# A change to a kernel

A Trainium2 kernel in raw Bass. Each change is traced through the code before it is run; then its result is given, and at the end why.

## The inputs

From the reference program:

~~~python
D_MODEL = 1024
BATCH = 1
SEQ = 256
DEPTH = 1
CHUNK = 64
N_META = 16
SB_BLOCK = 128
HEAD_DIM = 64
SB_HEADS = D_MODEL // 128
RW_HEADS = D_MODEL // 128
C_SB = SB_HEADS * HEAD_DIM
C_RW = RW_HEADS * HEAD_DIM
W_LORA = 64
A_LORA = 64
V_LORA = 32
G_LORA = 160
RW_COLS = 3 * C_RW + W_LORA + A_LORA + G_LORA
IN_COLS = 3 * C_SB + RW_COLS + 2 * D_MODEL
FFN_HIDDEN = ((8 * D_MODEL // 3 + 255) // 256) * 256
RMS_EPS = 1e-6
GN_EPS = 64e-5
DEPTH_2 = 2
N_MIX_HEADS = D_MODEL // HEAD_DIM
A_Q_HEADS = N_MIX_HEADS // 2
A_KV_HEADS = 2
B_Q_HEADS = N_MIX_HEADS - A_Q_HEADS
B_KV_HEADS = 2
MIX_WIDTH = (A_Q_HEADS + B_Q_HEADS) * HEAD_DIM
QA_W = A_Q_HEADS * HEAD_DIM
KVA_W = A_KV_HEADS * HEAD_DIM
QB_W = B_Q_HEADS * HEAD_DIM
KVB_W = B_KV_HEADS * HEAD_DIM
IN_WIDTH = QA_W + 2 * KVA_W + QB_W + 2 * KVB_W
SPLITS = [QA_W, QA_W + KVA_W, QA_W + 2 * KVA_W, QA_W + 2 * KVA_W + QB_W,
          QA_W + 2 * KVA_W + QB_W + KVB_W]
BLOCK = 128
WINDOW = 128
GRID_W = 64
def setup_inputs(seed=0):
    out = dict(first_inputs(seed))
    for name, value in second_inputs(seed + 1).items():
        if name != "x":
            out[name + "_2"] = value
    return out
def setup_inputs(seed=0):
    import zlib
    import numpy as np
    out = dict(_drawn_inputs(seed))
    spreads = {}
    factors = {'w_up': 3.917,
     'a0': 4.467,
     'k_k': 3.899,
     'k_a': 2.988,
     'ln_x_w': 3.396,
     'ln_x_b': 3.059,
     'qn_g_2': 8.0,
     'kn_g_2': 8.0,
     'sink_2': 8.0,
     'gn_a_g_2': 6.753,
     'gn_b_g_2': 7.287,
     'peer_u_2': 2.932}
    for name, (base, spread) in spreads.items():
        noise = np.random.default_rng([zlib.crc32(name.encode()), seed]).standard_normal(out[name].shape)
        drawn = base * np.exp(spread * noise) if base else spread * noise
        out[name] = __import__('jax').numpy.asarray(drawn.astype(out[name].dtype))
    for name, factor in factors.items():
        out[name] = (out[name] * factor).astype(out[name].dtype)
    return out
~~~

## The kernel

This version passes the check below. Parts that the changes do not touch are left out, as marked.

~~~python
from contextlib import ExitStack
import numpy as np
import concourse.bass as bass
from concourse import mybir
F32 = mybir.dt.float32
U32 = mybir.dt.uint32
F32R = mybir.dt.float32r
BF = mybir.dt.bfloat16
ALU = mybir.AluOpType
ACT = mybir.ActivationFunctionType
AXX = mybir.AxisListType.X
NT = 272
NQ = 256
# ... lines 14 to 20 left out
BLK = [(0, 16), (16, 128), (144, 128)]
# ... lines 22 to 39 left out
def constants():
# ... lines 41 to 58 left out
    lv = []
# ... lines 60 to 79 left out
        self.sem, self.n, self.at = {}, {}, {}
        self.make = None
    def up(self, key, *steps, by=1):
        if self.make and key not in self.sem:
            self.sem[key] = self.make(key)
        self.n[key] = self.n.get(key, 0) + by
        for x in steps:
            assert self.make or x not in self.at, x
            assert not self.make or self.at[x] == (key, self.n[key]), x
            self.at[x] = (key, self.n[key])
        return self.sem.get(key), by
    def to(self, *step):
        assert not self.make or step in self.at, step
        return self.at.get(step, ("", 0))
# ... lines 94 to 98 left out
    def wait_ge(self, key, n):
        if self.s.make and n > self.past.get(key, 0):
            self.past[key] = n
            if key not in self.s.sem:
                self.s.sem[key] = self.s.make(key)
            self.e.wait_ge(self.s.sem[key], n)
# ... lines 105 to 109 left out
    both, pool, dve = ("dve", "pool"), ("pool", "pool"), ("dve", "dve")
    def add(name, src, cut=True, dims=None, low=both):
# ... lines 112 to 148 left out
    def take(self, *name):
        u = self.m.units[self.i]
        assert u.name == name, (u.name, name)
        self.i += 1
        return u
# ... lines 154 to 160 left out
        self.i, self.name, self.src, self.cut = i, name, src, cut
# ... lines 162 to 169 left out
        self.hi, self.lo, self.half = [], [], []
# ... lines 171 to 180 left out
class Memory:
    def __init__(self, T, PB, d, out, kept):
        self.T, self.PB, self.d, self.kept = T, PB, d, kept
        self.raw, self.hi, self.lo = T["raw"], T["hi"], T["lo"]
        arena, H, sm = T["arena"], T["H"], T["sm"]
        self.arena, self.H, self.sm, self.wk, self.cst, self.pk, self.bcs = arena, H, sm, T["wk"], T["cst"], T["pk"], T["bcs"]
        self.units = []
        g = 0
        for i, (name, src, cut, dims, low) in enumerate(stream(d)):
# ... lines 190 to 202 left out
        self.one = self.C("ident").bitcast(BF)
# ... lines 204 to 208 left out
        self.SW, self.AA, self.KK, self.RN, self.CUM, self.KM, self.RK = (v4(t) for t in self.TMP)
        self.ATf, self.BTf, self.KTf, self.RTf = (ar(i * T1, T1) for i in range(4))
        self.AT, self.BT, self.KT, self.RT = (v4(t) for t in (self.ATf, self.BTf, self.KTf, self.RTf))
# ... lines 212 to 221 left out
        self.SC = sm[:, 44:52].rearrange("p (f b) -> p f b", f=4)
        self.NN = ar(11584, 4608).rearrange("p (a i n) -> p a i n", a=3, i=3)
        self.GA = ar(7488, 4096).rearrange("p (g t) -> p g t", g=16)
        self.WM = [ar(29248, 768), ar(16192, 6144), ar(16192 + 6144, 6144)]
        self.Y0, self.UU = ar(30016, 512), ar(30528, 512)
        self.ST = ar(31040, 256).rearrange("p (f v) -> p f v", f=4)
        self.yt2, self.YC, self.YQ = ar(31296, 1024), ar(16192, 1024), ar(17216, 1024)
        self.YT, self.ycv = v4(self.yt2), v4(self.YC)
# ... lines 230 to 259 left out
        at = [16384]
        def take(n, dt=F32):
            v = ar(at[0], n)
            at[0] += n
            return v if dt is F32 else v.bitcast(dt)
# ... lines 265 to 275 left out
        self.QB = [take(256) for _ in range(2)]
        self.REP = [take(256) for _ in range(2)]
        self.CAND = [take(256) for _ in range(2)]
# ... lines 279 to 311 left out
    def mat(self, i, k):
        n = BLK[i][1]
        return self.WM[i][0:n, k * 8 * n:(k + 1) * 8 * n].rearrange("p (h t) -> p h t", h=8)
    def mask(self, nm, n, hs, off=0):
        return self.C(nm)[0:n, off:off + n].unsqueeze(1).to_broadcast([n, hs, n])
    def parity(self, mv, par):
        return mv.rearrange("p (f two) t -> p f two t", two=2)[:, :, par, :]
    def heads(self, psum, n):
        return psum[0:n, 0:4 * n].rearrange("p (f t) -> p f t", f=4)
ALL = slice(None)
T1 = 4 * NT
M, A, S = ALU.mult, ALU.add, ALU.subtract
HALVES = [(t, k) for k in range(2) for t in range(2)]
OUT = {(t, hf): 4 + 2 * t + hf for t in range(2) for hf in range(2)}
# ... lines 326 to 331 stand in the diff
PAR = [slice(0, 64), slice(64, 128)]
def tensor(e, s, m):
    w, units, PB = Waits(e, s), Units(m), m.PB
    free = {b: [] for b in range(8)}
    turn = [0]
    def bank():
        turn[0] = (turn[0] + 1) % 4
        return turn[0]
    def emptied(b):
        for step in free[b]:
            w.wait_ge(*s.to(*step))
    def mm(o, l, r, start, stop):
        return e.matmul(o, l, r, start=start, stop=stop)
# ... lines 345 to 351 left out
    def warm(b, n):
        emptied(b)
        for _ in range(n):
            mm(PB[b][:, 0:256], m.one[:, 0:128], m.one, True, True)
    def product(u, o, moving, ready, *steps):
        for c in range(8):
            g = u.g[c // 4]
            w.wait_ge(*s.to("lo", g))
            w.wait_ge(*s.to(*ready(c)))
            x = mm3(o, u.chunk(c), moving(c), c == 0, c == 7)
            if c == 3:
# ... lines 363 to 370 stand in the diff
    w.wait_ge(*s.to("ident"))
    warm(7, 40)
    for c in range(8):
        b = c % 4
        emptied(b)
        w.wait_ge(*s.to("xs"))
        for i, (o, n) in enumerate(BLK):
            x = tp(PB[b][:, o:o + n], m.xs[0:n, i, c * 128:(c + 1) * 128])
        x.then_inc(*s.up("xt_ps", ("xt_ps", c)))
        free[b] = [("xt", c)]
    def rw_tile(n):
        i, rows = RWS[n]
        b = projected(units.take("rw", i), rows, 0, ("rw_ps", n))
        free[b] = [("shift_in", n)]
    for n in range(9):
        rw_tile(n)
    for f in range(4):
        cs = slice(f * 128, (f + 1) * 128)
        for name, r, step in (("sw", PAR[0], "tanh"), ("aa", PAR[1], "rw")):
            b = bank()
            emptied(b)
            w.wait_ge(*s.to("lora"))
            w.wait_ge(*(s.to("tanh") if step == "tanh" else s.to("rw", 0)))
# ... lines 394 to 397 left out
    for f in range(4):
        b = projected(units.take("q", f), 128, 16, ("q_ps", f))
        free[b] = [("q", f)]
    for f in range(4):
        b = bank()
        emptied(b)
# ... lines 404 to 406 left out
        free[b] = [("kkn", f)]
    for f in range(4):
        b = projected(units.take("k", f), 128, 0, ("k_ps", f))
        free[b] = [("k", f)]
    for g in range(4):
        u = units.take("v", g)
        for k in range(2):
            c = 2 * g + k
            for b, o, n in VB:
                emptied(b)
                w.wait_ge(*s.to("lo", u.g[k]))
# ... lines 418 to 421 left out
        free[b] = [("vs", i)]
# ... lines 423 to 431 left out
        free[b] = [("zm", h)]
    def att_c(h):
        b = 3 + h % 3
        s0, s1, s2 = m.SPb[h][:, 0:256], m.SPb[h][:, 256:400], m.SPb[h][0:16, 400:416]
# ... lines 436 to 444 left out
        free[b] = [("c2", h)]
# ... lines 446 to 458 left out
    for f in range(4):
        b = bank()
        emptied(b)
        w.wait_ge(*s.to("pr"))
        mm(PB[b][:, 0:NT], m.C("bones"), m.RK[:, f, :], True, True).then_inc(*s.up("heads_ps", ("bv_ps", f)))
        free[b] = [("bv", f)]
    for f in range(4):
        b, cs = bank(), slice(f * 128, (f + 1) * 128)
        emptied(b)
# ... lines 468 to 471 left out
        free[b] = [("gt", f)]
    for a, src in enumerate((m.BT, m.KT, m.VR)):
        for i, (o, n) in enumerate(BLK):
            b = 4 + (a * 3 + i) % 2
            emptied(b)
# ... lines 477 to 491 left out
            att_y(h - 1)
    att_y(7)
    for b in (6, 7):
        free[b] = [("ysb", b)]
    def pair_products(name, i, lhs, rhs, banks):
        o, n = BLK[i]
        for par in range(2):
            b, r = banks[par], PAR[par]
            emptied(b)
            for f in range(4):
# ... lines 502 to 514 stand in the diff
        bk = (0, 1) if i == 1 else (2, 3)
        for q in range(2):
            emptied(bk[q])
            w.wait_ge(*s.to("n", i, lv))
            for k in range(4):
                h = 4 * q + k
                x = mm(PB[bk[q]][0:n, k * n:(k + 1) * n], m.mat(i, Nk)[:, h, :], m.mat(i, Xk)[:, h, :], True, True)
            x.then_inc(*s.up("blocks_ps", ("p_ps", i, lv, q)))
            free[bk[q]] = [("p", i, lv, q)]
        for q in range(2):
            b = 4 + q if i == 1 else 6 + q
            emptied(b)
            w.wait_ge(*s.to("p", i, lv, q))
            for k in range(4):
                h = 4 * q + k
                x = mm(PB[b][0:n, k * n:(k + 1) * n], m.mat(i, Pk)[:, h, :], m.mat(i, XTk)[:, h, :], True, True)
            x.then_inc(*s.up("blocks_ps", ("xt_up_ps", i, lv, q)))
            free[b] = [("xt_up", i, lv, q)]
            if not final:
                b2 = bk[q]
                emptied(b2)
                for k in range(4):
                    h = 4 * q + k
# ... lines 538 to 606 stand in the diff
        for k in range(2):
            x = mm(PB[b][:, k * 256:(k + 1) * 256], m.C("bones"), m.YT[:, 2 * (b - 4) + k, :], True, True)
# ... lines 609 to 616 stand in the diff
        for k in range(2):
            f = 2 * (b - 6) + k
# ... lines 619 to 627 stand in the diff
        for side, name in enumerate(("sbo", "rwo")):
            u = units.take(name, g)
            uv = u.raw.rearrange("p (k c n) -> p k c n", k=2, c=4)
            for k in range(2):
                b = bs[k]
                emptied(b)
                w.wait_ge(*s.to("raw", u.i))
                for c in range(4):
                    w.wait_ge(*(s.to("y", c) if side else s.to("ysb", 7)))
                    x = mm(PB[b][:, side * 256:side * 256 + 256], uv[:, k, c, :], (m.YSB, m.ycv)[side][:, c, :], c == 0, c == 3)
                x.then_inc(*s.up("part", ("side_ps", g, side, k)))
        free[bs[0]] = [("mixed", g, 1, 0)]
        free[bs[1]] = [("mixed", g, 1, 1)]
    def rows_product(take, lhsT, nk, ready, banks, name, late=None):
        for c in range(nk):
# ... lines 643 to 646 left out
            for hf in range(2):
                g = u.g[hf]
                for t in range(2):
                    b = banks[t, hf]
                    emptied(b)
                    w.wait_ge(*s.to("lo", g))
# ... lines 653 to 656 left out
                    elif c == nk - 1:
# ... lines 658 to 662 left out
    rows_product(lambda c: units.take("out", c), lambda c: m.pair(m.HT, ALL, c, ALL), 8, lambda c: ("mx", c), OUT, "out_ps")
    emptied_by(OUT, "h1")
    def turned(tag, src, ready, chunks, nb, low=True):
        for c in chunks:
            b = 4 - nb + c % nb
            emptied(b)
# ... lines 669 to 675 left out
    def ffn_in(j):
        b = j % 4
        for side in range(2):
            u = units.take("fin", 2 * j + side)
# ... lines 680 to 683 left out
        free[b] = [("up", j)]
    def ffn_out(j):
        u = units.take("fout", j)
        for hf in range(2):
            g = u.g[hf]
            for t in range(2):
                b = OUT[t, hf]
                emptied(b)
                w.wait_ge(*s.to("lo", g))
# ... lines 693 to 707 left out
    for l in range(2):
        turned(("in", l), m.Hv, lambda t, k: ("hn", 2 * l, t, k), range(8), 4, low=False)
        def project(i, g, b0):
            u = units.take("win", l, i, g)
            for k in range(2):
                c = 2 * g + k
                for t in range(2):
                    emptied(b0 + t)
                    w.wait_ge(*s.to("lo", u.g[k]))
# ... lines 717 to 842 left out
        for j in range(128):
            u = units.take("v", l, j)
            for hf in range(2):
                g = u.g[hf]
                for t in range(2):
                    b = OUT[t, hf]
                    emptied(b)
                    w.wait_ge(*s.to("lo", g))
# ... lines 851 to 861 left out
def scalar(e, s, m):
    w, units, PB, sm = Waits(e, s), Units(m), m.PB, m.sm
    def split_high(n):
        for u in units.ahead(n):
            for k in range(2):
# ... lines 867 to 870 left out
                e.copy(u.hi[k], u.half[k]).then_inc(*s.up("hi", ("hi", g)))
    def take(*name):
        u = units.take(*name)
        split_high(u.i + 1 + AHEAD)
    def fn(o, a, f, bias=None, scale=1.0, acc=None):
        kw = {"scale": scale}
        if bias is not None:
            kw["bias"] = bias
        if acc is not None:
            kw["accum_out"] = acc
        return e.activation(o, a, f, **kw)
    def root_table():
        w.wait_ge(*s.to("one"))
        fn(sm[:, 255:256], sm[:, 254:255], ACT.Sqrt).then_inc(*s.up("root_table"))
# ... lines 885 to 889 left out
    for i, (x, n) in enumerate(m.tok):
        if i:
            w.wait_ge(*s.now("squares"))
        fn(m.scr[0:n, :], x, ACT.Square, acc=sm[0:n, i:i + 1]).then_inc(*s.up("squares", ("sq0", i)))
    w.wait_ge(*s.to("ms0"))
    fn(sm[:, 8:11], sm[:, 4:7], ACT.Sqrt).then_inc(*s.up("roots", ("root0",)))
# ... lines 896 to 899 left out
    for c in range(8):
        w.wait_ge(*s.to("xt_ps", c))
        fn(m.XT[0][:, c, :], PB[c % 4][:, 0:NT], ACT.Copy, scale=m.K("norm_mix", c)).then_inc(*s.up("xt_hi", ("xt_hi", c)))
    at = [0]
    def bank():
        at[0] = (at[0] + 1) % 4
        return at[0]
    def rw_tile(n):
        i, rows = RWS[n]
# ... lines 909 to 912 left out
        e.copy(m.PBF[0:rows, k, 1:273], PB[b][0:rows, 0:NT]).then_inc(*s.up("shift_in", ("shift_in", n)))
# ... lines 914 to 916 left out
    fn(m.RW[0:64, 12, :], m.RW[0:64, 12, :], ACT.Tanh).then_inc(*s.up("loras", ("tanh",)))
    for n in range(5, 9):
        rw_tile(n)
    for f in range(4):
        for name, dst in (("sw", m.SW), ("aa", m.AA)):
# ... lines 922 to 924 left out
            fn(dst[:, f, :], PB[b][:, 0:NT], ACT.Sigmoid, bias=bias).then_inc(*s.up("loras", (name, f)))
    for n in range(9, 15):
        rw_tile(n)
    for f in range(4):
# ... lines 929 to 931 left out
        e.mul(m.qT[:, f, :], PB[b][:, 0:NQ], 0.125).then_inc(*s.up("qkv", ("q", f)))
    w.wait_ge(*s.to("cum"))
    fn(m.RTf, m.TMP[4], ACT.Exp).then_inc(*s.up("decays"))
    fn(m.ATf, m.TMP[0], ACT.Exp).then_inc(*s.up("decays"))
    fn(m.KTf, m.TMP[4], ACT.Exp, scale=-1.0).then_inc(*s.up("decays"))
    fn(m.EM, m.CM, ACT.Exp).then_inc(*s.up("decays", ("decay",)))
    for f in range(4):
        bank()
    for f in range(4):
        take("k", f)
        b = bank()
        w.wait_ge(*s.to("k_ps", f))
        e.copy(m.kT[:, f, 0:NT], PB[b][:, 0:NT]).then_inc(*s.up("qkv", ("k", f)))
        if f == 1:
            w.wait_ge(*s.to("kkn", 3))
            fn(m.TMP[3], m.TMP[5], ACT.Sqrt).then_inc(*s.up("roots", ("kk_root",)))
    for g in range(4):
        take("v", g)
    for i, (b, o, n) in enumerate(VB):
        w.wait_ge(*s.to("v_ps"))
        e.copy(m.vS[0:n, i, :], PB[b][0:n, :]).then_inc(*s.up("qkv", ("vs", i)))
    w.wait_ge(*s.to("rw", 13))
    fn(m.RW[:, 13, :], m.RW[:, 13, :], ACT.Sigmoid).then_inc(*s.up("loras", ("g1",)))
    w.wait_ge(*s.to("rw", 14))
    fn(m.RW[0:32, 14, :], m.RW[0:32, 14, :], ACT.Sigmoid).then_inc(*s.up("loras", ("g2",)))
    def att_e(h):
        w.wait_ge(*s.to("za", h))
        fn(m.SPb[h], m.SPb[h], ACT.Exp, scale=-1.0).then_inc(*s.up("sticks", ("ze", h)))
    def att_l(h):
        w.wait_ge(*s.to("ze", h))
        fn(m.SPb[h], m.SPb[h], ACT.Ln, bias=1.0).then_inc(*s.up("sticks", ("zl", h)))
    def att_p(h):
        w.wait_ge(*s.to("c1", h))
        fn(m.ZM[h][:, 0:400], m.ZM[h][:, 0:400], ACT.Exp).then_inc(*s.up("sticks", ("p1", h)))
        w.wait_ge(*s.to("c2", h))
        fn(m.ZM[h][0:16, 400:416], m.ZM[h][0:16, 400:416], ACT.Exp).then_inc(*s.up("sticks", ("p2", h)))
# ... lines 968 to 971 left out
    for f in range(4):
        bank()
    for f in range(4):
        b = bank()
        w.wait_ge(*s.to("gt_ps", f))
        e.copy(m.GT[:, f, :], PB[b][:, 0:256]).then_inc(*s.up("loras", ("gt", f)))
    for a in range(3):
        for i, (o, n) in enumerate(BLK):
            w.wait_ge(*s.to("nn_ps", a, i))
            e.copy(m.NN[0:n, a, i, :], PB[4 + (a * 3 + i) % 2][0:n, :]).then_inc(*s.up("rows", ("nn", a, i)))
    for h in range(4, 8):
        att_e(h)
        att_p(h - 4)
    for h in range(4, 8):
        att_l(h)
    for h in range(4, 8):
        att_p(h)
    for b in (6, 7):
# ... lines 990 to 1027 stand in the diff
            w.wait_ge(*s.to("sum", g, k))
            e.copy(m.HT[0][:, 2 * g + k, :], m.mt[k][:, 0:256]).then_inc(*s.up("mix_hi", ("mh", g, k)))
    for g in range(4):
        take("sbo", g)
        if g:
            take("rwo", g)
            mix(g - 1)
        else:
            take("rwo", g)
    mix(3)
    for c in range(8):
        take("out", c)
    def squares(n):
        root_table()
        for t, k in HALVES:
            cs = slice(k * 512, (k + 1) * 512)
            w.wait_ge(*s.to(f"h{n}", t, k))
            fn(m.XN[:, t, cs], m.Hv[:, t, cs], ACT.Square, acc=m.SQ[:, k, t:t + 1]).then_inc(*s.up("squares", (f"sq{n}", t, k)))
    def turned(tag, chunks, nb, gain=None):
        for c in chunks:
            p, h = PB[4 - nb + c % nb][:, 0:256], m.HT[0][:, c, :]
            w.wait_ge(*s.to("turn_ps", tag, c))
            x = e.copy(h, p) if gain is None else fn(h, p, ACT.Copy, scale=m.K(gain, c))
            x.then_inc(*s.up("turn_hi", ("turn_hi", tag, c)))
    def turned_biased(tag, gain, bias, prev):
        for c in range(8):
            p, h, ty = PB[c % 4][:, 0:256], m.HT[0][:, c, :], m.TY[c % 2]
            if c % 2:
# ... lines 1056 to 1058 left out
                elif prev:
                    w.wait_ge(*s.to("turn", prev, 7))
                fn(ty, p, ACT.Identity, scale=m.K(gain, c), bias=m.K(bias, c)).then_inc(*s.up("biased", ("biased", tag, c)))
            w.wait_ge(*s.to("biased", tag, c))
            e.copy(h, ty).then_inc(*s.up("turn_hi", ("turn_hi", tag, c)))
    squares(1)
    w.wait_ge(*s.to("ms1"))
    fn(sm[:, 64:66], sm[:, 62:64], ACT.Sqrt).then_inc(*s.up("roots", ("root1",)))
    turned("ffn", range(8), 4, "norm_ffn")
    def ffn_in(j):
# ... lines 1069 to 1073 left out
        fn(m.SG[j % 2], PB[j % 4][:, 0:256], ACT.Silu).then_inc(*s.up("silu", ("silu", j)))
# ... lines 1075 to 1077 left out
        e.copy(m.AC[j % 2][0], m.SG[j % 2]).then_inc(*s.up("act_hi", ("act_hi", j)))
# ... lines 1079 to 1085 left out
    fn(sm[:, 64:66], sm[:, 62:64], ACT.Sqrt).then_inc(*s.up("roots", ("root2",)))
    def norm_root(n):
        root_table()
        w.wait_ge(*s.to("var_eps", n))
        fn(sm[:, 102:104], sm[:, 100:102], ACT.Sqrt).then_inc(*s.up("roots", ("ln_root", n)))
    norm_root(0)
    for l in range(2):
# ... lines 1093 to 1098 left out
        for t in range(2):
# ... lines 1100 to 1102 left out
            fn(m.PJ[:, t, 0:512], PB[4 + t][:, :], ACT.Square).then_inc(*s.up("qkv2", ("pj", l, 0, t)))
# ... lines 1104 to 1106 left out
        fn(m.rs[:, :, 0:8], m.s2[:, :, 0:8], ACT.Sqrt).then_inc(*s.up("roots", ("q_root", l)))
# ... lines 1108 to 1115 left out
        fn(m.rs[:, :, 8:10], m.s2[:, :, 8:10], ACT.Sqrt).then_inc(*s.up("roots", ("k_root", l)))
        for t in range(2):
            w.wait_ge(*s.to("k_rope", l, t))
            e.copy(m.PJ[:, t, 640:768], PB[6 + t][:, 128:256]).then_inc(*s.up("qkv2", *([("va", l)] if t else [])))
        qb = [m.QP[:, t, 640:1152].rearrange("p (j k e) -> p k j e", j=4, k=2) for t in range(2)]
        for t in range(2):
            src = PB[6 + t][:, 256:512].rearrange("p (j e) -> p j e", j=4)
            e.copy(qb[t][:, 0, :, :], src).then_inc(*s.up("qkv2", ("pj", l, 1, t)))
        take("win", l, 2, 0)
        take("win", l, 2, 1)
        def second_group():
            for t in range(2):
                w.wait_ge(*s.to("pj_ps", l, 2, t))
                src = PB[4 + t][:, 0:256].rearrange("p (j e) -> p j e", j=4)
                e.copy(qb[t][:, 1, :, :], src).then_inc(*s.up("qkv2"))
                e.copy(m.QP[:, t, 1152:1280], PB[4 + t][:, 256:384]).then_inc(*s.up("qkv2", *([("qb", l)] if t else [])))
                e.copy(m.PJ[:, t, 1408:1536], PB[4 + t][:, 384:512]).then_inc(*s.up("qkv2", ("pj", l, 2, t), *([("vb", l)] if t else [])))
        def at_scores(h):
# ... lines 1134 to 1136 left out
            for t in range(2):
# ... lines 1138 to 1140 left out
                x = fn(m.PX[i][:, t * 256:(t + 1) * 256], sv[:, t, :], ACT.Exp, bias=m.nmx[:, h, t:t + 1],
                       scale=0.125 if g else m.rs[:, t, h:h + 1], acc=m.den[:, h, t:t + 1])
# ... lines 1143 to 1147 left out
        for h in range(18):
# ... lines 1149 to 1156 left out
            if 9 <= h <= 16:
                w.wait_ge(*s.to("pt_ps", l, h - 1))
                w.wait_ge(*s.to("pv_ps", l, h - 4))
                e.copy(m.PT[(h - 1) % 3], PB[2 + (h - 1) % 2][:, :]).then_inc(*s.up("soft", ("pt", l, h - 1)))
            if h == 15:
                w.wait_ge(*s.to("o_ms", l, 0))
                fn(m.s16[:, :, 0:8], m.v16[:, :, 0:8], ACT.Sqrt).then_inc(*s.up("roots", ("o_root", l, 0)))
# ... lines 1164 to 1166 left out
        fn(m.s16[:, :, 8:16], m.v16[:, :, 8:16], ACT.Sqrt).then_inc(*s.up("roots", ("o_root", l, 1)))
# ... lines 1168 to 1174 left out
        def scored(a):
            w.wait_ge(*s.to("key_ps", l, a))
            e.copy(m.SCO[:, a, :], PB[2 + a % 2][:, 0:256]).then_inc(*s.up("queries", ("scored", l, a)))
# ... lines 1178 to 1229 left out
def vector(e, s, m):
    w, units, PB, sm, C, K = Waits(e, s), Units(m), m.PB, m.sm, m.C, m.K
    latest = ["setup"]
    tt = e.tensor_tensor
    def up(key, *steps):
        latest[0] = key
        return s.up(key, *steps)
    def own():
        w.wait_ge(*s.now(latest[0]))
# ... lines 1239 to 1242 left out
    def split_low(n):
        for u in units.ahead(n):
# ... lines 1245 to 1249 left out
            for k in range(2):
                g = u.g[k]
                if u.low[k] == "dve":
                    w.wait_ge(*s.to("hi", g))
                    tt(u.lo[k], u.half[k], u.hi[k].bitcast(F32), S).then_inc(*s.up("lo_dve", ("lo", g)))
    def take(*name):
        u = units.take(*name)
        split_low(u.i + 1 + AHEAD)
# ... lines 1258 to 1260 left out
    for i, (x, n) in enumerate(m.tok):
        w.wait_ge(*s.to("sq0", i))
        ts(sm[0:n, 4 + i:5 + i], sm[0:n, i:i + 1], 1.0 / 1024, 1e-6, M, A).then_inc(*up("norms", *([("ms0",)] if i == 2 else [])))
# ... lines 1264 to 1273 left out
    for n, (i, rows) in enumerate(RWS):
# ... lines 1275 to 1278 left out
        tt(m.DT[0:rows, :], m.PBF[0:rows, k, 0:NT], m.PBF[0:rows, k, 1:273], S).then_inc(*up("shift"))
        own()
        stt(m.RW[0:rows, i, :], m.DT[0:rows, :], m.pk[0:rows, o:o + 1], m.PBF[0:rows, k, 1:273], M, A).then_inc(*up("shift", ("rw", n)))
# ... lines 1282 to 1287 left out
    for f in range(4):
        e.tensor_tensor_scan(m.CUM[:, f, :], C("scan"), m.SW[:, f, :], 0.0, M, A).then_inc(*up("decay"))
# ... lines 1290 to 1294 left out
    tt(cv, cv, m.CM.unsqueeze(3).to_broadcast([128, 4, 2, 128]), S).then_inc(*up("decay"))
# ... lines 1296 to 1318 left out
    for f in range(4):
        own()
        ts(m.KM[:, f, :], m.AA[:, f, :], -1.0, K("k_a", f), A, M).then_inc(*up("decay"))
    own()
    stt(TMP[5], TMP[5], 1.0, m.kr2, A, M).then_inc(*up("decay"))
    w.wait_ge(*s.to("decay"))
    for i, (o, n) in enumerate(BLK):
        e.tensor_copy(m.EL[:, :, i:i + 1], m.RT[:, :, o + n - 1:o + n]).then_inc(*up("decay"))
    own()
    tt(m.SC, m.EL[:, :, 0:2], m.EM, M).then_inc(*up("decay"))
# ... lines 1329 to 1335 left out
    for f in range(4):
        stt(m.RK[:, f, :], m.R0[:, f, :], K("r_k", f), m.KM[:, f, :], M, M).then_inc(*up("decay", *([("pr",)] if f == 3 else [])))
    def att_z(h):
        w.wait_ge(*s.to("z_ps", h))
        own()
        tt(m.ZM[h], PB[h % 3][:, 0:416], C("zneg"), A).then_inc(*up("logits", ("zm", h)))
        own()
        stt(m.SPb[h], m.ZM[h], -1.0, m.ZM[h], M, ALU.max).then_inc(*up("logits", ("za", h)))
    def att_s(h):
        w.wait_ge(*s.to("zl", h))
        stt(m.SPb[h], m.ZM[h], 0.0, m.SPb[h], ALU.max, A).then_inc(*up("logits", ("zs", h)))
# ... lines 1347 to 1367 left out
    def masked(name, i, dst, banks, nm):
        n = BLK[i][1]
        for par in range(2):
            w.wait_ge(*s.to(name + "_ps", i, par))
            own()
            tt(m.parity(m.mat(i, dst), par), m.heads(PB[banks[par]], n), m.mask(nm, n, 4), M).then_inc(*up("blocks", (name, i, par)))
    w.wait_ge(*s.to("nn", 2, 2))
    for i in range(3):
        n = BLK[i][1]
        masked("mt", i, MTk, (0, 1), "strict")
        masked("x", i, Xk, (2, 3), "lv1")
        masked("lt", i, LTk, (4, 5), "strict")
        tt(m.mat(i, XTk), m.mat(i, MTk), m.mask("lvT", n, 8), M).then_inc(*up("blocks"))
        own()
        tt(m.mat(i, XTk), m.mat(i, XTk), m.mask("ident", n, 8), A).then_inc(*up("blocks"))
        own()
        tt(m.mat(i, Xk), m.mat(i, Xk), m.mask("ident", n, 8), A).then_inc(*up("blocks"))
        own()
        tt(m.mat(i, Nk), m.mat(i, MTk), m.mask("lvT", n, 8, 128), M).then_inc(*up("blocks", ("n", i, 1)))
    def level(i, lv):
        n = BLK[i][1]
        final = lv == (3 if n == 16 else 6)
        for q in range(2):
            hs, b, b2 = slice(4 * q, 4 * q + 4), (4 if i == 1 else 6) + q, (0 if i == 1 else 2) + q
            x, xt = m.mat(i, Xk)[:, hs, :], m.mat(i, XTk)[:, hs, :]
            if not final:
                w.wait_ge(*s.to("x_up_ps", i, lv, q))
                own()
                tt(x, x, m.heads(PB[b2], n), A).then_inc(*up("blocks", ("x_up", i, lv, q)))
            w.wait_ge(*s.to("xt_up_ps", i, lv, q))
            own()
            done = [("n", i, lv + 1)] if final and q else []
            tt(xt, xt, m.heads(PB[b], n), A).then_inc(*up("blocks", ("xt_up", i, lv, q), *done))
        if not final:
            own()
            tt(m.mat(i, Nk), m.mat(i, MTk), m.mask("lvT", n, 8, (lv + 1) * 128), M).then_inc(*up("blocks", ("n", i, lv + 1)))
    for lv in range(1, 7):
        for i in (1, 2):
            level(i, lv)
# ... lines 1407 to 1442 stand in the diff
        own()
# ... lines 1444 to 1461 stand in the diff
        own()
        ts(m.ycv[:, f, :], m.ycv[:, f, :], K("ln_x_w", f), K("ln_x_b", f), M, A).then_inc(*up("centre"))
    own()
    tt(m.ycv, m.ycv, m.BV[:, :, 16:NT], A).then_inc(*up("centre"))
    w.wait_ge(*s.to("gt", 3))
    own()
    for f in range(4):
        tt(m.ycv[:, f, :], m.ycv[:, f, :], m.GT[:, f, :], M).then_inc(*up("centre", ("y", f)))
    def mix(g):
        bs = (2 * g % 4, 2 * g % 4 + 1)
        w.wait_ge(*s.to("ga", 15))
        w.wait_ge(*s.to("side_ps", g, 1, 1))
        own()
        for side in range(2):
            cs = slice(256 * side, 256 * side + 256)
            for k in range(2):
                tt(m.mt[k][:, cs], PB[bs[k]][:, cs], m.GA[:, 8 * side + 2 * g + k, :], M).then_inc(*up("mix", ("mixed", g, side, k)))
        own()
        for k in range(2):
            tt(m.mt[k][:, 0:256], m.mt[k][:, 0:256], m.mt[k][:, 256:512], A).then_inc(*up("mix", ("sum", g, k)))
# ... lines 1482 to 1493 left out
    def add_to_h(n, name):
        for t, k in HALVES:
            hs = m.Hv[:, t, k * 512:(k + 1) * 512]
            w.wait_ge(*s.to(name, t, k))
            tt(hs, PB[OUT[t, k]][:, :], hs, A).then_inc(*up("residual", (f"h{n}", t, k)))
    def rms(n):
        w.wait_ge(*s.to(f"sq{n}", 1, 1))
        own()
        tt(sm[:, 60:62], m.SQ[:, 0, :], m.SQ[:, 1, :], A).then_inc(*up("norms"))
        own()
        ts(sm[:, 62:64], sm[:, 60:62], 1.0 / 1024, 1e-6, M, A).then_inc(*up("norms", (f"ms{n}",)))
# ... lines 1505 to 1512 left out
    def turned_biased(tag, gain, bias, *done):
# ... lines 1514 to 1517 left out
        for c in range(8):
            if c % 2 == 0:
                w.wait_ge(*s.to("turn_ps", tag, c))
                own()
                ts(m.TY[0], PB[c % 4][:, 0:256], K(gain, c), K(bias, c), M, A).then_inc(*up("biased_dve", ("biased", tag, c)))
# ... lines 1523 to 1547 left out
    def layer_norm(n, src, name, piece=None):
# ... lines 1549 to 1561 left out
        ts(sm[:, 100:102], m.MV[:, :, 1], 1e-5, None, A).then_inc(*up("stats", ("var_eps", n)))
# ... lines 1563 to 1577 left out
    e.tensor_copy(m.IOT, C("iota").unsqueeze(2).to_broadcast([128, 128, 2])).then_inc(*up("setup"))
    own()
    for l in range(2):
# ... lines 1581 to 1587 left out
        def mean(h0, h1, step):
            own()
            ts(m.s2[:, :, h0:h1], m.ss[:, :, h0:h1], 1.0 / 64, 1e-6, M, A).then_inc(*up("rope", (step, l)))
# ... lines 1591 to 1603 left out
        def q_sum():
            own()
            for t in range(2):
                qp = QP[:, t, 0:512].rearrange("p (j k e) -> p k j e", j=4, k=2)
                q3, r3 = heads(QK[:, t, 0:512], 8), heads(QR[:, t, 0:512], 8)
                for k in range(2):
                    js = slice(4 * k, 4 * k + 4)
                    tt(qp[:, k, :, :], q3[:, js, :], r3[:, js, :], A).then_inc(*up("rope", *([("qa", l)] if t and k else [])))
# ... lines 1612 to 1624 left out
            e.tensor_copy(m.QT[:, f, :], PB[2 + f % 2][:, 0:256]).then_inc(*up("tiles", ("qt", l, f)))
# ... lines 1626 to 1716 left out
                e.tensor_copy(m.PT[(h - 1) % 3], PB[2 + (h - 1) % 2][:, :]).then_inc(*up("tiles", ("pt", l, h - 1)))
# ... lines 1718 to 1898 left out
def gpsimd(e, s, m):
    w, units = Waits(e, s), Units(m)
    tt = e.tensor_tensor
# ... lines 1902 to 1908 left out
    def take(*name):
        u = units.take(*name)
        split_low(u.i + 1 + AHEAD)
# ... lines 1912 to 1914 left out
    def tables(l):
        co = m.C("cos").rearrange("p (t e) -> p t e", t=2)
        si = m.C("sin").rearrange("p (t a s i) -> p t a s i", t=2, a=2, s=2)
        for k in range(2):
            gain = m.bcs[:, 136 * l + 64 * k:136 * l + 64 * k + 64]
            ga = gain.rearrange("p (a s i) -> p a s i", a=2, s=2)
# ... lines 1921 to 1931 left out
    for i, rows in RWS:
# ... lines 1933 to 2017 left out
def program(nc, d, out):
    ctx = ExitStack()
    with ctx:
# ... lines 2021 to 2023 left out
             "lo": sb("lo", PARTS * HU, F32R),
# ... lines 2025 to 2028 left out
        PB = [ctx.enter_context(nc.psum_tensor(f"pb{i}", [128, 512], F32)) for i in range(8)]
# ... lines 2030 to 2032 left out
        for engine in (tensor, scalar, vector, gpsimd, sync):
# ... lines 2034 to 2038 left out
        def _(e):
            tensor(e, s, m)
        @block.scalar
        def _(e):
            scalar(e, s, m)
        @block.vector
        def _(e):
            vector(e, s, m)
        @block.gpsimd
        def _(e):
            gpsimd(e, s, m)
        @block.sync
        def _(e):
# ... lines 2052 to 2094 left out
    row = np.concatenate([np.asarray(x[n])[l] for l in range(2) for n in ("qn_g_2", "kn_g_2", "sink_2")])
# ... lines 2096 to 2115 left out
~~~

## The check

Each version is built for the chip and then run in the instruction-level simulator with its race detector on. The run must end, and the outputs must be finite and agree with the reference within bounds. A version can fail by a data race, a semaphore race, a deadlock, NaN or inf, wrong values, a read of memory that it has not written, or a refusal by the build. The simulator fills memory that was never written with NaN and refuses most reads of bytes that still belong to an earlier tile.

## Change 1, to the kernel above

~~~diff
--- before.py
+++ after.py
@@ -326,6 +326,10 @@
 OB = {(0, 0): 0, (0, 1): 1, (1, 0): 4, (1, 1): 5}
 MTk, LTk, Xk, XTk, Pk, Nk = range(6)
 RBk, RKk = Xk, Pk
+RB = {1: (0, 1), 2: (6, 7)}
+RK = {1: (2, 3), 2: (0, 1)}
+YB = {1: (2, 3), 2: (6, 7)}
+GATE_BANK = (6, 7, 6, 6, 7, 0, 1, 2, 3, 0, 1, 2, 3, 0, 1, 2)
 VB = [(4, 0, 128), (5, 128, 128), (6, 256, 16)]
 HC = [slice(64 * h, 64 * h + 64) for h in range(8)]
 RWS = [(12, 128)] + [(i, 128) for i in range(4, 8)] + [(i, 128) for i in range(4)] + [(i, 128) for i in range(8, 12)] + [(13, 128), (14, 128)]
@@ -363,8 +367,8 @@
                 x.then_inc(*s.up("part", ("part", g)))
             if c == 7:
                 x.then_inc(*s.up("part", ("part", g), *steps))
-    def projected(u, rows, lo, step):
-        b = bank()
+    def projected(u, rows, lo, step, b=None):
+        b = bank() if b is None else b
         emptied(b)
         product(u, PB[b][0:rows, 0:NT - lo], lambda c: m.pair(m.XT, ALL, c, slice(lo, NT)), lambda c: ("xt", c), step)
         return b
@@ -502,13 +506,16 @@
                 x = mm(PB[b][0:n, f * n:(f + 1) * n], lhs[r, f, o:o + n], rhs[r, f, o:o + n], True, True)
             x.then_inc(*s.up("blocks_ps", (name + "_ps", i, par)))
             free[b] = [(name, i, par)]
-    def gate(g):
-        b = projected(units.take("gate", g), 128, 16, ("ga_ps", g))
+    gates = iter(range(16))
+    def gate():
+        g = next(gates)
+        b = projected(units.take("gate", g), 128, 16, ("ga_ps", g), GATE_BANK[g])
         free[b] = [("ga", g)]
     for i in range(3):
         pair_products("mt", i, m.BT, m.AT, (0, 1))
         pair_products("x", i, m.AT, m.BT, (2, 3))
         pair_products("lt", i, m.KT, m.AT, (4, 5))
+        gate()
     def level(i, lv):
         n = BLK[i][1]
         final = lv == (3 if n == 16 else 6)
@@ -538,69 +545,109 @@
                     x = mm(PB[b2][0:n, k * n:(k + 1) * n], m.mat(i, XTk)[:, h, :], m.mat(i, Pk)[:, h, :], True, True)
                 x.then_inc(*s.up("blocks_ps", ("x_up_ps", i, lv, q)))
                 free[b2] = [("x_up", i, lv, q)]
+    def heads_of(par):
+        return [(f, 2 * f + par) for f in range(4)]
+    def y0_rows(i, b):
+        n = BLK[i][1]
+        emptied(b)
+        w.wait_ge(*s.to("n", i, 1))
+        for par in range(2):
+            for f, h in heads_of(par):
+                o = 256 * par + 64 * f
+                x = mm(PB[b][0:n, o:o + 64], m.mat(i, LTk)[:, h, :], m.NN[0:n, 2, i, HC[h]], i == 0 or h == 0, i == 0)
+        if i == 0:
+            x.then_inc(*s.up("state_ps", ("y0_ps", i)))
+            free[b] = [("y0", i)]
+    def y0_state(i, b):
+        s0, n = BLK[i]
+        w.wait_ge(*s.to("st", i - 1))
+        for par in range(2):
+            for f, h in heads_of(par):
+                o = 256 * par + 64 * f
+                x = mm(PB[b][0:n, o:o + 64], m.AT[PAR[par], f, s0:s0 + n], m.ST[PAR[par], f, :], False, h == 7)
+        x.then_inc(*s.up("state_ps", ("y0_ps", i)))
+        free[b] = [("y0", i)]
+    def solved(i, b):
+        n = BLK[i][1]
+        emptied(b)
+        w.wait_ge(*(s.to("n", i, 7) if i else s.to("n", 0, 4)))
+        w.wait_ge(*s.to("y0", i))
+        for h in range(8):
+            x = mm(PB[b][0:n, HC[h]], m.mat(i, XTk)[:, h, :], m.Y0[0:n, HC[h]], True, True)
+        x.then_inc(*s.up("state_ps", ("u_ps", i)))
+        free[b] = [("u", i)]
+    def state_rows(i, b):
+        n = BLK[i][1]
+        emptied(b)
+        for h in range(8):
+            dst = PB[b][PAR[h % 2], h // 2 * 64:h // 2 * 64 + 64]
+            mm(dst, m.NN[0:n, 1, i, HC[h]], m.NN[0:n, 2, i, HC[h]], h < 2, False)
+    def state_solved(i, b):
+        n = BLK[i][1]
+        w.wait_ge(*s.to("u", i))
+        for h in range(8):
+            dst = PB[b][PAR[h % 2], h // 2 * 64:h // 2 * 64 + 64]
+            x = mm(dst, m.NN[0:n, 0, i, HC[h]], m.UU[0:n, HC[h]], False, h > 5)
+        x.then_inc(*s.up("state_ps", ("st_ps", i)))
+        free[b] = [("st", i)]
+    def yt_state(i):
+        s0, n = BLK[i]
+        for par in range(2):
+            emptied(YB[i][par])
+            w.wait_ge(*s.to("st", i - 1))
+            for f, h in heads_of(par):
+                mm(PB[YB[i][par]][PAR[par], f * 128:(f + 1) * 128], m.ST[PAR[par], f, :], m.RT[PAR[par], f, s0:s0 + n], f == 0, False)
+    def yt_rows(i):
+        n = BLK[i][1]
+        for par in range(2):
+            w.wait_ge(*s.to("rk", i, par))
+            for f, h in heads_of(par):
+                mm(PB[YB[i][par]][PAR[par], f * 128:(f + 1) * 128], m.NN[0:n, 2, i, HC[h]], m.mat(i, RKk)[:, h, :], False, False)
+    def yt_solved(i):
+        n = BLK[i][1]
+        w.wait_ge(*s.to("u", i))
+        for par in range(2):
+            w.wait_ge(*s.to("rb", i, par))
+            for f, h in heads_of(par):
+                x = mm(PB[YB[i][par]][PAR[par], f * 128:(f + 1) * 128], m.UU[0:n, HC[h]], m.mat(i, RBk)[:, h, :], False, f == 3)
+            x.then_inc(*s.up("state_ps", ("yt_ps", i, par)))
+            free[YB[i][par]] = [("yt", i, par)]
     for lv in range(1, 7):
-        for i in (1, 2):
-            level(i, lv)
+        level(1, lv)
+        if lv == 4:
+            y0_rows(0, 3)
+        elif lv == 5:
+            solved(0, 3)
+        elif lv == 6:
+            state_rows(0, 3)
+            state_solved(0, 3)
+        level(2, lv)
         if lv < 4:
             level(0, lv)
-    for i in (1, 2):
-        w.wait_ge(*s.to("n", i, 7))
-        pair_products("rb", i, m.BT, m.RT, (0, 1))
-        pair_products("rk", i, m.KT, m.RT, (2, 3))
-    gates = 0
-    for i in range(3):
-        o, n = BLK[i]
-        for par in range(2):
-            r = PAR[par]
-            emptied(par)
-            w.wait_ge(*(s.to("rk", i, 1) if i else s.to("n", 0, 4)))
-            if i:
-                w.wait_ge(*s.to("st", i - 1))
-            for f in range(4):
-                h = 2 * f + par
-                dst = PB[par][0:n, f * 64:f * 64 + 64]
-                if i:
-                    mm(dst, m.AT[r, f, o:o + n], m.ST[r, f, :], True, False)
-                x = mm(dst, m.mat(i, LTk)[:, h, :], m.NN[0:n, 2, i, HC[h]], i == 0, True)
-            x.then_inc(*s.up("state_ps", ("y0_ps", i, par)))
-            free[par] = [("y0", i, par)]
-        if i:
-            gate(gates)
-            gates += 1
-        emptied(2)
-        w.wait_ge(*s.to("y0", i, 1))
-        for h in range(8):
-            x = mm(PB[2][0:n, HC[h]], m.mat(i, XTk)[:, h, :], m.Y0[0:n, HC[h]], True, True)
-        x.then_inc(*s.up("state_ps", ("u_ps", i)))
-        free[2] = [("u", i)]
-        if i:
-            gate(gates)
-            gates += 1
-            for par in range(2):
-                b, r = 4 + par + 2 * (i - 1), PAR[par]
-                emptied(b)
-                for f in range(4):
-                    h = 2 * f + par
-                    dst = PB[b][r, f * 128:(f + 1) * 128]
-                    mm(dst, m.ST[r, f, :], m.RT[r, f, o:o + n], True, False)
-                    mm(dst, m.NN[0:n, 2, i, HC[h]], m.mat(i, RKk)[:, h, :], False, False)
-                    w.wait_ge(*s.to("u", i))
-                    x = mm(dst, m.UU[0:n, HC[h]], m.mat(i, RBk)[:, h, :], False, True)
-                x.then_inc(*s.up("state_ps", ("yt_ps", i, par)))
-                free[b] = [("yt", i, par)]
-        if i < 2:
-            emptied(3)
-            for h in range(8):
-                f, r = h // 2, PAR[h % 2]
-                dst = PB[3][r, f * 64:f * 64 + 64]
-                mm(dst, m.NN[0:n, 1, i, HC[h]], m.NN[0:n, 2, i, HC[h]], True, False)
-                w.wait_ge(*s.to("u", i))
-                x = mm(dst, m.NN[0:n, 0, i, HC[h]], m.UU[0:n, HC[h]], False, True)
-            x.then_inc(*s.up("state_ps", ("st_ps", i)))
-            free[3] = [("st", i)]
-    for _ in range(3):
-        gate(gates)
-        gates += 1
+    y0_rows(1, 4)
+    y0_state(1, 4)
+    pair_products("rb", 1, m.BT, m.RT, RB[1])
+    pair_products("rk", 1, m.KT, m.RT, RK[1])
+    w.wait_ge(*s.to("n", 2, 7))
+    pair_products("rb", 2, m.BT, m.RT, RB[2])
+    solved(1, 5)
+    pair_products("rk", 2, m.KT, m.RT, RK[2])
+    gate()
+    yt_state(1)
+    state_rows(1, 4)
+    state_solved(1, 4)
+    gate()
+    yt_rows(1)
+    yt_solved(1)
+    y0_rows(2, 5)
+    y0_state(2, 5)
+    yt_state(2)
+    yt_rows(2)
+    solved(2, 4)
+    gate()
+    yt_solved(2)
+    for _ in range(2):
+        gate()
     for b in (4, 5):
         emptied(b)
         w.wait_ge(*s.to("yt", 2, 1))
@@ -609,8 +656,7 @@
         x.then_inc(*s.up("heads_ps", ("mean_ps", b)))
         free[b] = [("yc", b)]
     for _ in range(3):
-        gate(gates)
-        gates += 1
+        gate()
     for b in (6, 7):
         emptied(b)
         w.wait_ge(*s.to("yq"))
@@ -619,9 +665,8 @@
             x = mm(PB[b][:, k * 256:(k + 1) * 256], m.C("bones"), m.YQ[:, f * 256:(f + 1) * 256], True, True)
         x.then_inc(*s.up("heads_ps", ("var_ps", b)))
         free[b] = [("var", b)]
-    while gates < 16:
-        gate(gates)
-        gates += 1
+    for _ in range(5):
+        gate()
     warm(7, 10)
     for g in range(4):
         bs = [bank(), bank()]
@@ -990,38 +1035,64 @@
         w.wait_ge(*s.to("ysb_ps", 7))
         src = PB[b][:, :].rearrange("p (f t) -> p f t", f=2)
         e.copy(m.YSB[:, 2 * (b - 6):2 * (b - 6) + 2, :], src).then_inc(*s.up("sticks", ("ysb", b)))
-    gates = [0]
+    gates = iter(range(16))
     def gate():
-        g = gates[0]
-        gates[0] += 1
+        g = next(gates)
         take("gate", g)
-        b = bank()
         w.wait_ge(*s.to("ga_ps", g))
-        fn(m.GA[:, g, :], PB[b][:, 0:NQ], ACT.Sigmoid).then_inc(*s.up("gates", ("ga", g)))
+        fn(m.GA[:, g, :], PB[GATE_BANK[g]][:, 0:NQ], ACT.Sigmoid).then_inc(*s.up("gates", ("ga", g)))
+    for _ in range(3):
+        gate()
     def level(i, lv):
         n = BLK[i][1]
         for q in range(2):
             b = q if i == 1 else 2 + q
             w.wait_ge(*s.to("p_ps", i, lv, q))
             e.copy(m.mat(i, Pk)[:, 4 * q:4 * q + 4, :], m.heads(PB[b], n)).then_inc(*s.up("powers", ("p", i, lv, q)))
+    def right_side(i, b):
+        n = BLK[i][1]
+        w.wait_ge(*s.to("y0_ps", i))
+        y = m.Y0[0:n, :].rearrange("p (f two v) -> p two f v", f=4, two=2)
+        e.copy(y, PB[b][0:n, :].rearrange("p (two f v) -> p two f v", f=4, two=2)).then_inc(*s.up("states", ("y0", i)))
+    def solved(i, b):
+        n = BLK[i][1]
+        w.wait_ge(*s.to("u_ps", i))
+        e.copy(m.UU[0:n, :], PB[b][0:n, :]).then_inc(*s.up("states", ("u", i)))
+    def outputs(i):
+        o, n = BLK[i]
+        for par in range(2):
+            w.wait_ge(*s.to("yt_ps", i, par))
+            src = PB[YB[i][par]][PAR[par], :].rearrange("p (f t) -> p f t", f=4)
+            e.copy(m.YT[PAR[par], :, o - 16:o - 16 + n], src).then_inc(*s.up("outputs", ("yt", i, par)))
     for lv in range(1, 7):
-        for i in (1, 2):
-            level(i, lv)
+        level(1, lv)
+        if lv == 4:
+            right_side(0, 3)
+        elif lv == 5:
+            solved(0, 3)
+        elif lv == 6:
+            w.wait_ge(*s.to("st_ps", 0))
+            w.wait_ge(*s.to("pr"))
+            for f in range(4):
+                x = fn(m.ST[:, f, :], PB[3][:, f * 64:f * 64 + 64], ACT.Copy, scale=m.SC[:, f, 0:1])
+                x.then_inc(*s.up("states", *([("st", 0)] if f == 3 else [])))
+        level(2, lv)
         if lv < 4:
             level(0, lv)
-    for i in (1, 2):
-        o, n = BLK[i]
-        gate()
-        gate()
-        for par in range(2):
-            w.wait_ge(*s.to("yt_ps", i, par))
-            src = PB[4 + par + 2 * (i - 1)][PAR[par], :].rearrange("p (f t) -> p f t", f=4)
-            e.copy(m.YT[PAR[par], :, o - 16:o - 16 + n], src).then_inc(*s.up("outputs", ("yt", i, par)))
-    for _ in range(8):
+    right_side(1, 4)
+    solved(1, 5)
+    gate()
+    gate()
+    outputs(1)
+    right_side(2, 5)
+    solved(2, 4)
+    gate()
+    outputs(2)
+    for _ in range(5):
         gate()
     w.wait_ge(*s.to("var", 7))
     fn(m.yt2, m.yt2, ACT.Sqrt).then_inc(*s.up("roots", ("gn_root",)))
-    while gates[0] < 16:
+    for _ in range(5):
         gate()
     def mix(g):
         for k in range(2):
@@ -1407,36 +1478,16 @@
         if lv < 4:
             level(0, lv)
     for i in (1, 2):
-        masked("rb", i, RBk, (0, 1), "incl")
-        masked("rk", i, RKk, (2, 3), "incl")
-    gates = iter(range(16))
-    def gate():
-        take("gate", next(gates))
-    for i in range(3):
-        n = BLK[i][1]
-        for par in range(2):
-            y = m.Y0[0:n, :].rearrange("p (f two v) -> p f two v", f=4, two=2)[:, :, par, :]
-            w.wait_ge(*s.to("y0_ps", i, par))
-            own()
-            e.tensor_copy(y, PB[par][0:n, 0:256].rearrange("p (f v) -> p f v", f=4)).then_inc(*up("states", ("y0", i, par)))
-        if i:
-            gate()
-        w.wait_ge(*s.to("u_ps", i))
-        own()
-        e.tensor_copy(m.UU[0:n, :], PB[2][0:n, :]).then_inc(*up("states", ("u", i)))
-        if i:
-            gate()
-        if i < 2:
-            src = PB[3][:, 0:256].rearrange("p (f v) -> p f v", f=4)
-            w.wait_ge(*s.to("st_ps", i))
-            own()
-            if i:
-                tt(m.ST, m.ST, src, A).then_inc(*up("states"))
-                own()
-                src = m.ST
-            tt(m.ST, src, m.SC[:, :, i:i + 1].to_broadcast([128, 4, 64]), M).then_inc(*up("states", ("st", i)))
-    for _ in range(3):
-        gate()
+        masked("rb", i, RBk, RB[i], "incl")
+        masked("rk", i, RKk, RK[i], "incl")
+    w.wait_ge(*s.to("st_ps", 1))
+    w.wait_ge(*s.to("st", 0))
+    own()
+    tt(m.ST, m.ST, PB[4][:, 0:256].rearrange("p (f v) -> p f v", f=4), A).then_inc(*up("blocks"))
+    own()
+    tt(m.ST, m.ST, m.SC[:, :, 1:2].to_broadcast([128, 4, 64]), M).then_inc(*up("blocks", ("st", 1)))
+    for g in range(16):
+        take("gate", g)
     for b in (4, 5):
         cs = slice(512 * (b - 4), 512 * (b - 4) + 512)
         w.wait_ge(*s.to("mean_ps", b))
@@ -1444,18 +1495,12 @@
         stt(m.YC[:, cs], PB[b][:, :], -1.0 / 64, m.yt2[:, cs], M, A).then_inc(*up("centre", ("yc", b)))
     own()
     tt(m.YQ, m.YC, m.YC, M).then_inc(*up("centre", ("yq",)))
-    for _ in range(3):
-        gate()
     for b in (6, 7):
         w.wait_ge(*s.to("var_ps", b))
         own()
         ts(m.yt2[:, 512 * (b - 6):512 * (b - 6) + 512], PB[b][:, :], 1.0 / 64, 64e-5, M, A).then_inc(*up("centre", ("var", b)))
-    for _ in range(2):
-        gate()
     w.wait_ge(*s.to("gn_root"))
     e.reciprocal(m.yt2, m.yt2).then_inc(*up("centre"))
-    for _ in gates:
-        take("gate", _)
     own()
     tt(m.YC, m.YC, m.yt2, M).then_inc(*up("centre"))
     for f in range(4):
~~~

### Trace

1. The hunks, in order.
- Constants: bank tables `RB`, `RK`, `YB`, `GATE_BANK`.
- `projected` takes an optional fixed bank.
- Tensor `gate()` uses `GATE_BANK`; one gate follows each block's mt/x/lt products (banks 6, 7, 6).
- Tensor state recurrence is split into `y0_rows`, `y0_state`, `solved`, `state_rows`, `state_solved`, `yt_*`. Block 0 moves into the level loop on bank 3. Y0 occupies one bank with both parities. Start flags change.
- Remaining tensor gates: 3, then 5.
- Scalar takes over the copies to `Y0` and `UU` and the scaling of `ST` for block 0, on semaphore "states".
- Vector: `masked` uses the new banks, the `ST` update is on "blocks", all 16 gate takes are in one place.

2. Gate counts. Tensor: 3 + 3 + 2 + 3 + 5 = 16. Scalar: 3 + 2 + 1 + 5 + 5 = 16. `bank()` is no longer called for gates on either engine; before, 16 calls left the turn unchanged mod 4, so the later `bs` values stay.

3. Does vector's late `take("gate", g)` starve early gates? Tensor gates 0 to 2 wait on `("lo", g)`. Vector emits its "lo" splits only in `split_low`, up to `u.i + 1 + AHEAD`. Its gate takes now come after `("st", 1)`, which needs tensor past gates 0 to 3 (gate 3 precedes `state_solved(1, 4)`). If gate units have `low[k] == "dve"`, this is a cycle unless AHEAD covers them. The `low` of the gate units and AHEAD are left out; `pool = ("pool", "pool")` exists as an option. No finding rests here.

4. Accumulation flags. The Trainium skill, "PSUM — Partial Sum Buffer", states that a start matmul clears the written-bits of the whole bank over the quadrants it writes, and that a matmul without start overwrites where the bit is clear and adds where set.
- `y0_rows(1, 4)`: h runs 0, 2, 4, 6, 1, 3, 5, 7; start only at h = 0, n = 128, all quadrants cleared. The other seven column groups overwrite, `y0_state` adds. Correct. For i = 0 each matmul starts and nothing adds.
- `state_rows`: h = 0 starts partitions 0 to 63, h = 1 starts 64 to 127; h = 2 to 7 overwrite new columns; `state_solved` adds.
- `yt_state`: f = 0 starts the 64 partitions of that parity, then `yt_rows` and `yt_solved` add.
- An intervening start in the same bank? yt(1) holds banks 2, 3 while gate 4 uses 7 and state uses 4. yt(2) holds 6, 7 while `solved(2, 4)` uses 4 and gate 5 uses 0. None intrudes.

5. Do the two parities of `y0_state` collide? `m.AT[PAR[par], f, ...]` and `m.ST[PAR[par], f, :]` are 64-partition operands: par 0 starts at partition 0, par 1 at partition 64. The Trainium skill, "TensorE: Matmul & The Clock Gate", ties the row tile to the operands' start partition, and says matmuls in distinct row groups run concurrently. So par 0 is row tile 0 and par 1 is row tile 64. Outputs for i = 1: `PB[4][0:128, o:o + 64]`, o = 0, 64, 128, 192 for par 0 and 256 to 448 for par 1. Both write bank 4, all four quadrants.

6. What orders them? The only wait is `w.wait_ge(*s.to("st", i - 1))` before both loops. The matmul (par 0, f 3, h 6) is followed directly by (par 1, f 0, h 1); the only `then_inc` is on the last. The PSUM page states that different row tiles cannot access one bank at the same time, that software has to synchronise them, and that two such writes into one bank and quadrant raised the collision error at 4 or more columns; these write 64. In-order start and end does not exclude overlap. The removed code sent each parity to `PB[par]`, banks 0 and 1, as `pair_products` and `yt_state` (`YB[i][par]`) still do. This is a PSUM bank conflict, repeated in `y0_state(2, 5)` on bank 5.

7. Bank 3 inside the level loop. At lv 4, `free[3]` holds `("x_up", 2, 3, 1)` replaced by level(0, 3)'s `("p", 0, 3, 1)`, awaited by `emptied`. `level(2, 4)` then awaits `("y0", 0)`, which scalar issues before its `level(2, 4)` copies and after `level(1, 4)`; no cycle. At lv 5 `solved(0, 3)` awaits `("x_up", 2, 4, 1)` from vector, and `("n", 0, 4)`. At lv 6 `level(2, 6)` awaits `("st", 0)`, the fourth scalar increment.

8. Scalar's `ST` for block 0 reads `m.SC`. It waits on `("pr",)`, a "decay" increment issued after `tt(m.SC, ...)` on the same semaphore and engine, so the count includes that write. An fp32 `[128,1]` pointer scale is legal for an activation.

9. Reuse of `Y0`, `UU`, `ST`.
- `right_side(1)` waits `y0_ps 1`, later on "state_ps" than `u_ps 0`, the reader of `Y0`. Likewise `y0_ps 2` follows `u_ps 1`.
- `UU` for block 1 waits `u_ps 1`, after `st_ps 0`. For block 2 it waits `u_ps 2`, after `yt_ps 1`.
- Vector overwrites `ST` after `st_ps 1`; tensor issues `y0_state(1)` and `yt_state(1)` before `state_solved(1)`, and matmuls complete in program order.

10. RB and RK overwrite `Xk` and `Pk`. `masked("rb", 1)` waits `rb_ps`, which follows all level matmuls on "blocks_ps". Scalar's last `Pk` write `("p", 1, 6, q)` was awaited by tensor earlier. The dropped wait on `("n", 1, 7)` is covered by `emptied(4)` in `y0_rows(1, 4)` and by `solved`. Banks: rb 2 on 6, 7 awaits `xt_up 2`; rk 2 on 0, 1 awaits `rb 1`; gate 3 on 6 awaits `("rb", 2, 0)`; `yt_state(2)` awaits gates 3 and 4, which scalar issues before `outputs(1)`. Order on all three engines agrees.

11. Early `GA` writes. `GA` is `ar(7488, 4096)`; gates 0 to 2 write 7488 to 8256. `ATf` to `RTf` end at 4 × 1088 = 4352, `NN` starts at 11584. The placement of `TMP`, `SPb`, `ZM` is left out; scalar's gate follows its `ysb` copies, and banks 6, 7 await `("ysb", b)`.

12. Weighing. The open point of step 3 depends on unprinted lines. The flags, copies and reuse waits close on printed lines. The one fault that the printed lines show is step 6: two row tiles writing one bank with nothing between them, first at `y0_state(1, 4)`. The forecast is a PSUM bank conflict.

Verdict before the run: it fails with a data race (chance of passing: 27 in 100).

### Result

The version failed with a data race.

~~~text
PsumBankConflict: PSUM bank conflict (core 0): PE WRITE(pb4) and the earlier PE WRITE(pb4) both use PSUM bank 4, partitions 0-31, and nothing orders them: the earlier instruction is PE instruction #1422 and engine PE is only synchronized with PE instructions through #1402. PSUM collision: two Tensor Engine matmuls from different row tiles (stationary operands at SBUF partitions 0 and 64, tiling mode 64x128) write the same PSUM bank quadrant (partitions 0-127 and 0-127) without ordering. The PE array runs different row tiles of one tiling mode concurrently; on trn2 this is NRT error 1004 (PSUM_COLLISION) at 4 or more fp32 columns per matmul and silently wrong sums at 1-2 columns.
Prior Instruction I-1699 :  PE Matmult out=[dt.float32@pb4_set+192:[[512, 128], [1, 64]]] in=[dt.float32@arena_set+31232:[[32768, 64], [1, 64]], dt.float32@arena_set+832:[[32768, 64], [1, 128]]] start_tensor_calc=False stop_tensor_calc=False tile_size=(64, 128) tile_position=(0, 0) 
Current Instruction I-1700 :  PE Matmult out=[dt.float32@pb4_set+256:[[512, 128], [1, 64]]] in=[dt.float32@arena_set+2128192:[[32768, 64], [1, 64]], dt.float32@arena_set+2097168:[[32768, 64], [1, 128]]] start_tensor_calc=False stop_tensor_calc=False tile_size=(64, 128) tile_position=(64, 0) 
~~~

## Trying a fix

Step 6 found it. Instructions I-1699 and I-1700 are h 6 at `pb4_set+192`, tile position (0, 0), and h 1 at `+256`, position (64, 0), in `y0_state(1, 4)`. PE is synchronized only through #1402, so a completion wait between the parities is missing; `y0_state(2, 5)` shares the helper.

~~~diff
--- before.py
+++ after.py
@@ -563,4 +563,7 @@
         w.wait_ge(*s.to("st", i - 1))
         for par in range(2):
+            if par:
+                x.then_inc(*s.up("state_ps", ("y0_half", i)))
+                w.wait_ge(*s.to("y0_half", i))
             for f, h in heads_of(par):
                 o = 256 * par + 64 * f
~~~

The increment sits on the matmul for h 6, and the tensor engine waits for it before h 1, so row tile 0 has finished in the bank before row tile 64 writes. Both blocks are covered. Named steps absorb the extra `state_ps` count, and `y0_ps` still follows the last matmul. The wait needs only an earlier matmul, so it adds no cycle. Hidden gate-unit splits and arena placements after this point remain the risk. Chance of passing: 85 in 100.

The patched version passed the check.

The run confirms that the wait between the parities removes the conflict in both blocks; the patched version was not run on a chip. The patch cures the fault: the two row tiles still share a bank, but the second starts only after the first has completed. It keeps the one-bank layout and gives up the overlap of the two parities in `y0_state`. Giving each parity its own bank there would be another place to mend.

## Why change 1 failed

The rule comes from the Trainium skill, "PSUM — Partial Sum Buffer": different row tiles may not write one bank quadrant at once, even in disjoint columns, and software has to keep them apart. Before the change, one bank per parity did that. A chip would be harmed: the page reports error 1004 at 4 or more fp32 columns, and these matmuls write 64 (not run on a chip).

The trace in hindsight. Steps 5 and 6 decided it. The repeat at `y0_state(2, 5)` was not reported, since the run ended at the first conflict; the patch covers it because both calls share the helper.

Step 10 is false in "covered by `emptied(4)` in `y0_rows(1, 4)`": that waits on `("xt_up", 1, 6, 0)`, one "blocks" increment before `("n", 1, 7)`. The gap is harmless, since the rb products read `BT` and `RT`, and `solved` carries the wait for `XTk`.

Steps 3 and 11 rested on left-out lines. The patched version keeps the late vector gate takes and the early `GA` writes and passed, so neither brought a deadlock or a race in the check.

To carry over. When a change packs matmul outputs that had separate PSUM banks into one bank, check the start partition of each matmul's operands. Matmuls from different row tiles of one tiling mode that write the same bank quadrant need separate banks, or a completion wait or an explicit drain between them, even when their columns are disjoint.
